# A change to a kernel

A Trainium2 kernel in Tile. Each change is traced through the code before it is run; then its result is given, and at the end why.

## The inputs

From the reference program:

~~~python
D_MODEL = 2048
BATCH = 1
SEQ = 512
DEPTH = 2
N_MIXERS = 2
N_FOX_LAYERS = (DEPTH + 1) // 2
N_RET_LAYERS = DEPTH // 2
FOX_HEAD_DIM = 128
FOX_HEADS = D_MODEL // FOX_HEAD_DIM
FOX_WIDTH = FOX_HEADS * FOX_HEAD_DIM
FOX_BLOCK = 128
FOX_IN_COLS = 4 * FOX_WIDTH + FOX_HEADS
RET_QK_DIM = 256
RET_HEADS = D_MODEL // RET_QK_DIM
RET_V_DIM = 2 * RET_QK_DIM
RET_QK_WIDTH = RET_HEADS * RET_QK_DIM
RET_V_WIDTH = RET_HEADS * RET_V_DIM
RET_CHUNK = 128
RET_IN_COLS = 2 * RET_QK_WIDTH + 2 * RET_V_WIDTH
ROPE_BASE = 10000.0
LN_EPS = 1e-5
GN_EPS = 1e-6
QK_EPS = 1e-6
DEEPNORM_ALPHA = (2.0 * DEPTH) ** 0.25
DEEPNORM_BETA = (8.0 * DEPTH) ** -0.25
kernel_name = "fox_retnet_interleaved_deepnorm"
_drawn_inputs = setup_inputs
def setup_inputs(seed: int = 0) -> dict:
    key = jax.random.key(seed)
    ks = jax.random.split(key, 10)
    std_in = D_MODEL ** -0.5
    fox_col_scale = jnp.ones((FOX_IN_COLS,), jnp.float32).at[2 * FOX_WIDTH:3 * FOX_WIDTH].set(DEEPNORM_BETA)
    ret_col_scale = jnp.ones((RET_IN_COLS,), jnp.float32).at[
        2 * RET_QK_WIDTH:2 * RET_QK_WIDTH + RET_V_WIDTH].set(DEEPNORM_BETA)
    x = jax.random.normal(ks[0], (BATCH, SEQ, D_MODEL), jnp.float32)
    fox_w_in = jax.random.normal(ks[1], (N_FOX_LAYERS, D_MODEL, FOX_IN_COLS), jnp.float32) * std_in * fox_col_scale
    fox_b_f = 3.0 + 0.5 * jax.random.normal(ks[2], (N_FOX_LAYERS, FOX_HEADS), jnp.float32)
    fox_q_gain = 1.0 + 0.02 * jax.random.normal(ks[3], (N_FOX_LAYERS, FOX_HEAD_DIM), jnp.float32)
    fox_k_gain = 1.0 + 0.02 * jax.random.normal(ks[4], (N_FOX_LAYERS, FOX_HEAD_DIM), jnp.float32)
    fox_w_out = (jax.random.normal(ks[5], (N_FOX_LAYERS, FOX_WIDTH, D_MODEL), jnp.float32)
                 * (FOX_WIDTH ** -0.5) * DEEPNORM_BETA)
    ret_w_in = jax.random.normal(ks[6], (N_RET_LAYERS, D_MODEL, RET_IN_COLS), jnp.float32) * std_in * ret_col_scale
    ret_w_out = (jax.random.normal(ks[7], (N_RET_LAYERS, RET_V_WIDTH, D_MODEL), jnp.float32)
                 * (RET_V_WIDTH ** -0.5) * DEEPNORM_BETA)
    ln_gain = 1.0 + 0.02 * jax.random.normal(ks[8], (DEPTH, D_MODEL), jnp.float32)
    ln_bias = 0.02 * jax.random.normal(ks[9], (DEPTH, D_MODEL), jnp.float32)
    return {"x": x, "fox_w_in": fox_w_in, "fox_b_f": fox_b_f, "fox_q_gain": fox_q_gain,
            "fox_k_gain": fox_k_gain, "fox_w_out": fox_w_out, "ret_w_in": ret_w_in,
            "ret_w_out": ret_w_out, "ln_gain": ln_gain, "ln_bias": ln_bias}
def setup_inputs(seed=0):
    import zlib
    import numpy as np
    out = dict(_drawn_inputs(seed))
    spreads = {}
    factors = {'fox_b_f': 55.256, 'fox_q_gain': 31.324, 'fox_k_gain': 87.062}
    for name, (base, spread) in spreads.items():
        noise = np.random.default_rng([zlib.crc32(name.encode()), seed]).standard_normal(out[name].shape)
        drawn = base * np.exp(spread * noise) if base else spread * noise
        out[name] = __import__('jax').numpy.asarray(drawn.astype(out[name].dtype))
    for name, factor in factors.items():
        out[name] = (out[name] * factor).astype(out[name].dtype)
    return out
~~~

## The kernel

This version passes the check below. Parts that the changes do not touch are left out, as marked.

~~~python
from contextlib import ExitStack
from functools import partial
import numpy as np
import concourse.bass as bass
import concourse.tile as tile
from concourse import mybir
from concourse.masks import make_identity, make_causal_mask
from concourse._compat import with_exitstack
F32 = mybir.dt.float32
F32R = mybir.dt.float32r
I32 = mybir.dt.int32
AF = mybir.ActivationFunctionType
ALU = mybir.AluOpType
P = 128
D = 2048
S = 512
KT = D // P
ST = S // P
FH = 16
RH = 8
# ... lines 21 to 23 left out
ALPHA = 4.0 ** 0.25
# ... lines 25 to 27 left out
HOME = {"a11": ("f0", "f1"), "s1": ("f2", "f3"), "a12": ("f4", "f5"), "s2": ("f6", "f7"), "s4": ("f8", "f9"),
# ... lines 29 to 32 left out
        at = [(c + p.startswith("+"), p.strip("+"), c) for c in range(n) for p in g]
# ... lines 34 to 37 left out
ORDER = (("p1", "+p5"), ("p6",), ("p3", "p7"), ("p2", "p4"))
EARLY = (("p1",), ("p5",), ("p2", "p6"), ("p3",), ("p7",), ("p4",))
BOTH = [(k, n, c, m) for k in (1, 2) for c in range(2) for n in range(2) for m in range(2)]
EACH = [[(k, n, c, m) for k in (1, 2) for c in range(2) for n in range(2)] for m in range(2)]
EACH_N = [[(k, n, c, m) for k in (1, 2) for n in range(2) for c in range(4)] for m in range(2)]
HELD = ([(1, 0, c, m) for c in range(4) for m in range(2)] + [(1, 1, c, 0) for c in range(4)]
# ... lines 44 to 52 left out
def dve(n):
    return 0.067 + n / 960
def act(n):
    return 0.06 + n / 1120
class Order:
    def __init__(self):
        self.free = dict(RINGS)
        self.later = []
        self.now = 0
        self.tasks = []
        self.debt = [0.0, 0.0]
        self.line = []
        self.at = self.loaded = self.added = self.split = 0
    def take(self, ring):
        assert self.free[ring] > 0, ring
        self.free[ring] -= 1
    def give(self, ring, after=0):
        if after:
            self.later.append((self.now + after, ring))
        else:
            self.free[ring] += 1
# ... lines 74 to 78 left out
    def spawn(self, steps, rank=2):
        task = dict(steps=steps, last=self.now - 1, rank=rank)
        try:
            task["need"] = next(steps)
        except StopIteration:
            return
        at = sum(t["rank"] <= rank for t in self.tasks)
        self.tasks.insert(at, task)
    def step(self, forced=False, rank=2):
# ... lines 88 to 91 left out
    def each(self, forced, rank):
        went = False
        for task in list(self.tasks):
# ... lines 95 to 97 left out
            if self.now < task["last"] + n.get("wait", 1) or not n.get("until", lambda: True)():
# ... lines 99 to 113 left out
    time = 0.0
# ... lines 115 to 124 left out
        block.at = len(self.line)
# ... lines 126 to 136 left out
    def slot(self):
# ... lines 138 to 140 left out
        self.time = 2.72 if self.line[i].u.wide else 2.88
# ... lines 142 to 153 left out
        while self.loaded < min(i + 9, n) and all(self.free[r] >= k for r, k in self.line[self.loaded].rings().items()):
# ... lines 155 to 157 left out
        self.require(b.ready)
        b.multiply()
        self.most = (LIMIT[0], 2.4) if b.p == "p6" and b.last else LIMIT
        self.step()
        self.at += 1
    def split_one(self):
# ... lines 164 to 166 left out
        self.require(b.ready)
# ... lines 168 to 171 left out
def need(dve=0.0, act=0.0, pe=0.0, wait=1, until=lambda: True, **rings):
    return dict(dve=dve, act=act, pe=pe, wait=wait, until=until, rings=rings)
@with_exitstack
def trunk(ctx: ExitStack, tc: tile.TileContext, xq, x, fb_f, columns, wf_in, narrow, wide, ln_g, ln_b, rot, decay,
          out):
    nc = tc.nc
    home = dict(HOME)
    pool = ctx.enter_context(tc.tile_pool(name="sb", bufs=1))
    psum = ctx.enter_context(tc.tile_pool(name="ps", bufs=1, space=bass.MemoryType.PSUM))
    dram = ctx.enter_context(tc.tile_pool(name="dr", bufs=1, space=bass.MemoryType.DRAM))
    o = Order()
    spawn, take, give, free, require = o.spawn, o.take, o.give, o.free, o.require
# ... lines 184 to 189 left out
    def tmp(name):
        take("tmp")
# ... lines 192 to 194 left out
    def mmp():
        take("mmp")
# ... lines 197 to 204 left out
    take("mmp")
# ... lines 206 to 215 left out
    def rsqrt_steps(dst, src, n, scale, eps, steps=True):
        h = pool.tile([P, n], F32, name="rsq_h", tag=f"rsq_h{n}")
        t = pool.tile([P, n], F32, name="rsq_t", tag=f"rsq_t{n}")
        nc.vector.tensor_scalar(h, src, 0.5 * scale, 0.5 * eps, op0=ALU.mult, op1=ALU.add)
        nc.vector.tensor_scalar(t.bitcast(I32), h.bitcast(I32), 1, None, op0=ALU.logical_shift_right)
        nc.vector.tensor_scalar(dst.bitcast(I32), t.bitcast(I32), -1.0, float(0x5EF759DF - 2 ** 31),
                                op0=ALU.mult, op1=ALU.add)
        for i in range(3):
            if i == 1 and steps:
                yield need(dve=1.2, wait=0)
            nc.vector.tensor_mul(t, dst, dst)
            nc.vector.tensor_mul(t, t, h)
            nc.vector.scalar_tensor_tensor(dst, t, 1.5, dst, op0=ALU.subtract, op1=ALU.mult)
    def split(src, h, l):
        nc.scalar.activation(h, src, AF.Copy)
        nc.vector.tensor_sub(l, src, f32(h))
    def mm3(ps, a, b, start, stop):
        nc.tensor.matmul(ps, a[0], b[0], start=start, stop=False, skip_group_check=True)
        nc.tensor.matmul(ps, a[0], b[1], start=False, stop=False, skip_group_check=True)
        nc.tensor.matmul(ps, a[1], b[0], start=False, stop=stop, skip_group_check=True)
    forms, ready = {}, {}
# ... lines 237 to 242 stand in the diff
            ready[name].update(range(k0, k1))
    banks = ["b0", "b1", "b2"]
    stock, whose = ["st0", "st1", "st2"], {}
    room = []
    def split_room():
        room.append(pool.tile([P, 2, 1024], F32, name="room", tag="g2"))
        stock.append("room")
        give("st")
        give("y0")
    def join_room():
        yield need(until=lambda: "room" in stock and free["y0"])
        stock.remove("room")
        take("st")
        take("y0")
        give("g2")
    def in_room(i, shape):
        n = int(np.prod(shape[1:]))
        letters = "abcd"[:len(shape) - 1]
        cut = dict(zip(letters, shape[1:]))
        return room[0][:, i, :n].rearrange(f"p ({' '.join(letters)}) -> p {' '.join(letters)}", **cut)
    def new_raw(shape):
        require(lambda: free["st"])
        take("st")
        tag = stock.pop(0)
        t = in_room(1, shape) if tag == "room" else pool.tile(shape, F32, name="w_raw", tag=tag)
        whose[id(t)] = tag, t
        return t
    def end_raw(t):
        stock.append(whose.pop(id(t))[0])
        give("st")
    class Unit:
        def __init__(self, w, n, sink, rows=True, u2="k0", p1="k0"):
            self.w, self.n, self.sink, self.rows, self.u2, self.p1 = w, n, sink, rows, u2, p1
            self.wide = w is wide
            self.shape = [P, 2, 512] if self.wide else [P, 4, 256]
# ... lines 278 to 285 left out
        def accumulator(self, b):
# ... lines 287 to 289 left out
            require(lambda: free[self.tags[b]])
            take(self.tags[b])
            t = psum.tile([P, 2, 512], F32, name="acc", tag=self.tags[b])
            return t if self.wide else t[:, 0].rearrange("p (e n) -> p e n", e=2)
        def leave(self, b):
            give(self.tags[b])
        def keep(self, what, bank):
            n = self.shape[2]
            if self.wide or what == "u2":
                tag = {"p1": self.p1, "p2": "k0", "p5": "k1"}.get(what, self.u2) if self.wide else self.u2
# ... lines 300 to 306 stand in the diff
            else:
                tag = "k1"
                if what == "p1":
                    require(lambda: free[tag])
                    take(tag)
                    self.p15 = pool.tile([P, 2, 2, n], F32, name="p15", tag=tag)
                    self.p15_users = 2
                t = self.p15[:, int(what == "p5")]
            self.kept[what] = t, tag
            nc.scalar.activation(t, self.bank[bank], AF.Copy)
            o.debt[1] += act(2 * n)
        def hand(self, m, n, what):
            t, tag = self.kept[what]
            def done(after=0):
                if not self.wide and what != "u2":
# ... lines 322 to 325 left out
            self.sink(m, n, t, done)
        def after(self, p):
            b, k = self.bank, self.kept
            cost = dve(2 * self.shape[2])
            if p == "p2" and "p1" not in k:
                self.keep("p2", "y")
                self.leave("y")
            elif p == "p1" and "p2" in k:
# ... lines 334 to 336 left out
            elif p == "p1":
                self.keep("p1", "x")
            if p == "p5":
                self.keep("p5", "z")
                if self.early:
                    self.sum_ahead()
            if p == "p6":
                self.keep("u2", "x")
            if p == "p2" and "p1" in k:
                nc.vector.tensor_add(k["p1"][0], b["y"], k["p1"][0])
                o.debt[0] += cost
                self.leave("y")
                self.hand(0, 0, "p1")
            if p == "p3":
                nc.vector.tensor_sub(k["u2"][0], b["z"], k["u2"][0])
                o.debt[0] += cost
                self.leave("z")
                self.hand(0, 1, "u2")
            if p == "p7":
                nc.vector.tensor_sub(k["p5"][0], k["p5"][0], b["x"])
                o.debt[0] += cost
                self.hand(1, 1, "p5")
                if self.early:
                    self.sink(1, 0, b["x"], lambda: self.leave("x"), part=0)
            if p == "p4" and not self.early:
                self.sink(1, 0, b["x"], lambda after=0: self.leave("x"))
            if p == "p4" and self.early and not self.last:
                self.sink(1, 0, b["y"], lambda: self.leave("y"), part=1)
        def sum_ahead(self):
            for i in range(2):
                t = pool.tile([P, 2, 2, 512], F32, name="v_sum", tag=home["s1"][i])
                for c in range(2):
                    self.summed["p7", 2 * i + c] = t[:, c]
            def steps():
                for c in range(4):
                    d = self.summed["p7", c].rearrange("p a b -> p (a b)")
                    yield need()
                    nc.sync.dma_start(d, self.source("12", c))
                    yield need()
                    nc.gpsimd.dma_start(d, self.source("22", c), accum_op=ALU.add)
            spawn(steps(), 0)
        def run(self, order=ORDER, then={}, leaves=False, last=False):
            self.early = order is EARLY
            self.leaves, self.last = leaves, last
            order = blocks_of(self.blocks, *order)
            for i, (p, c) in enumerate(order):
                shares = i + 1 < len(order) and order[i + 1] == (SHARES.get(p), c)
                shared = i > 0 and order[i - 1] == ({"p7": "p3", "p4": "p2"}.get(p), c)
                e = (0,) if last and p == "p4" else (0, 1)
                o.push(Block(self, p, c, e, shares, shared, then.get(i), then.get(p)))
            for c in range(4 if last else 0):
                o.push(Block(self, "p4", c, (1,), False, False, None, None))
    class Block:
        before = None
# ... lines 391 to 424 left out
        def add(self):
            u, p, c = self.u, self.p, self.c
            if p in ("p2", "p3") and self.shares:
                u.lent[p, c] = self.t
            if p == "p7" and not self.sums:
                other = u.lent.pop(("p3", c))
                nc.vector.tensor_add(self.t, self.t, other)
                end_raw(other)
            elif p in ("p5", "p6", "p4") and not self.sums:
                t = u.lent.pop(("p2", c)) if self.shared else self.t
                nc.vector.tensor_add(u.chain[c], u.chain[c], t)
                end_raw(t)
            else:
                return 0.0
            return 1.14
# ... lines 440 to 466 left out
        def ready(self):
            n = self.u.shape[1]
            return ready.get(FORM[self.p], set()).issuperset(range(n * self.c, n * self.c + n))
        def multiply(self):
# ... lines 471 to 473 left out
            new = u.left[p] == u.blocks and (p in ("p1", "p2", "p5") or b == "y")
# ... lines 475 to 493 left out
    def multiply(u, bank, a, w, c, new, end, es=(0, 1)):
# ... lines 495 to 503 left out
    class Plain:
        def __init__(self, w, n, sink, tags, rows=True, kind="a"):
# ... lines 506 to 511 left out
        def run(self, order, then={}, before={}, ahead={}):
            for i, b in enumerate(order):
                same = last if i and order[i - 1][:3] == b[:3] else None
                last = PlainBlock(self, *b, same, then.get(i), before.get(i), ahead.get(i))
                o.push(last)
        def left_half(self):
            return all(self.left[1, n] <= self.blocks for n in range(2))
        def accumulator(self, m, n):
# ... lines 520 to 522 left out
            if self.wide or m not in self.pair:
# ... lines 524 to 526 left out
                self.pair[at] = psum.tile([P, 2, 512], F32, name="acc", tag=tag)
# ... lines 528 to 535 left out
    class PlainBlock:
# ... lines 537 to 544 left out
        def load(self):
            if self.ahead:
                self.ahead()
            if not self.same:
                self.t = new_raw(self.u.shape)
                nc.sync.dma_start(self.t.rearrange("p a b -> p (a b)"), self.u.w[self.u.n, self.n, self.k - 1, self.c])
        def add(self):
            return 0.0
        def split(self):
# ... lines 554 to 558 left out
            end_raw(self.t)
            return True
        def ready(self):
            n = self.u.shape[1]
            return ready.get(f"{self.u.kind}{self.m + 1}{self.k}", set()).issuperset(range(n * self.c, n * self.c + n))
        def multiply(self):
            u, at = self.u, (self.m, self.n)
            new = u.left[at] == 2 * u.blocks
            if new:
                u.bank[at] = u.accumulator(*at)
            u.left[at] -= 1
            multiply(u, u.bank[at], forms[f"{u.kind}{self.m + 1}{self.k}"], self.w, self.c, new, u.left[at] == 0)
        def finish(self):
            at = self.m, self.n
            if self.u.left[at] == 0 and at in self.u.bank:
                self.u.sink(*at, self.u.bank.pop(at), lambda after=0: self.u.leave(*at))
            if self.then:
                self.then()
    aq = {}
    def new_quarters(m):
        for q, t in (("11", home["s4"][0]), ("12", home["s4"][1])) if m == 0 else (("21", "g0"), ("22", "g2")):
            aq[q] = raw8(t)
            if m:
                take(t)
    there = set()
    def combine(rest, plain):
        cut = lambda q, c: aq[q][:, 4 * c:4 * c + 4]
        for q in ("21", "22") if rest else ():
            for c in range(2):
                yield need(dve=1.14, act=0.97, until=lambda: (q, c) in there)
                if c == 0:
                    new_form("a" + q)
                split_form("a" + q, cut(q, c), 4 * c, 4 * c + 4)
        yield need(g1=1)
        take("g1")
        t = raw8("g1")
        t = t[:, :4], t[:, 4:]
        for name in ("s1", "s2"):
            for c in range(2):
                yield need(dve=1.14, until=lambda: {("21", c), ("22", c)} <= there)
                if c == 0:
                    new_form(name)
                if name == "s1":
# ... lines 602 to 605 left out
                split_form(name, t[c], 4 * c, 4 * c + 4)
            if name == "s1":
# ... lines 608 to 613 left out
        new_form("s4")
        for c in range(2):
            yield need(dve=1.14, act=0.97)
            split_form("s4", t[c], 4 * c, 4 * c + 4)
        give("g1")
        yield need(until=plain.left_half)
        new_form("s3")
        for c in range(2):
            yield need(dve=1.14, act=0.97)
            split_form("s3", cut("21", c), 4 * c, 4 * c + 4)
        give("g0")
    values = [dram.tile([P, ST, 512], F32, name=f"values{g}") for g in range(4)]
    gates = [dram.tile([P, ST, 512], F32, name=f"gates{g}") for g in range(4)]
    yf = [{f: dram.tile([P, 8, 256] if i == 0 else [P, 2, 8, P], F32, name=f"y_{f}{i}")
           for f in (("a11", "a12", "a21", "a22") if i == 0 else FORM.values())} for i in range(3)]
    z_norm = [dram.tile([P, D], F32, name=f"z_norm{s}") for s in range(ST)]
    z_res = {(s, c): dram.tile([P, 512], F32, name=f"z_res{s}{c}") for s in range(ST) for c in range(4)}
    z_half = {(s, c): dram.tile([P, 512], F32, name=f"z_half{s}{c}") for s in range(ST) for c in range(4)}
    given = [0, 0]
    def give_forms(i, half, m, at, y, ny):
# ... lines 634 to 672 stand in the diff
            yield need(act=0.97)
            nc.scalar.activation(t, tile, AF.Tanh, scale=0.5)
            yield need(dve=1.14)
            nc.vector.scalar_tensor_tensor(t, t, 1.0, tile, op0=ALU.add, op1=ALU.mult)
            return
        for e in range(2):
            yield need(act=0.5, mmp=1)
            th = mmp()
            nc.scalar.activation(th, t[:, e], AF.Tanh, scale=0.5)
            yield need(dve=0.6)
            nc.vector.scalar_tensor_tensor(t[:, e], th, 1.0, t[:, e], op0=ALU.add, op1=ALU.mult)
            give("mmp")
    def load_x(q, c, parts=1):
        for i in range(parts):
            n = 1024 // parts
            t = aq[q][:, 4 * c:4 * c + 4].rearrange("p a b -> p (a b)")
            nc.sync.dma_start(t[:, i * n:i * n + n], xq[int(q[0]) - 1, int(q[1]) - 1, c, :, i * n:i * n + n])
    def split_x(q, c, parts=1):
        if c == 0:
            new_form("a" + q)
        for i in range(parts):
            k = 4 * c + 4 // parts * i, 4 * c + 4 // parts * (i + 1)
            split_form("a" + q, aq[q][:, k[0]:k[1]], *k)
        there.add((q, c))
    fox = dict(heads=0, norms=0)
    def forget():
        yield need(tmp=2)
# ... lines 700 to 703 left out
        yield need(dve=2.0, act=0.8, wait=4, until=lambda: len(ready.get("a22", ())) == 8 and free["g2"])
# ... lines 705 to 707 left out
        take("g2")
        parts = []
        wp = pool.tile([P, 2, 24, FH], F32R, name="wf_parts", tag="g2")
        for src, n, at in ((wf, KT, 0), (ws, 8, KT)):
            t = [wp[:, i, at:at + n] for i in range(2)]
            split(src, *t)
            parts += [[p[:, k:k + 8] for p in t] for k in range(0, n, 8)]
        give("tmp")
        give("tmp")
        ps = None
        for m, pair in enumerate(((("a11", parts[0]), ("a12", parts[1])), (("s1", parts[0]), ("a22", parts[2])))):
            yield need(pe=5.6, mmp=1 - m)
            ps = ps if m else mmp()
            for i, (f, w) in enumerate(pair):
# ... lines 722 to 726 left out
        yield need(act=2.0, dve=0.6)
# ... lines 728 to 731 left out
        nc.vector.tensor_scalar(u, a, 1.0, None, op0=ALU.add)
        yield need(act=0.6, dve=1.2)
        nc.scalar.activation(c, u, AF.Ln)
        nc.vector.tensor_scalar(u, u, -1.0, None, op0=ALU.add)
        nc.vector.tensor_sub(a, a, u)
        yield need(dve=2.0)
# ... lines 738 to 752 left out
    class Pair:
        def __init__(self, i):
# ... lines 755 to 758 left out
            self.tags = HOME["s2"] if i == 7 else ("g0", "g1")
            spare = HOME["s1"][0], HOME["s4"][0]
            self.room = {6: (("d0", "g2"), spare), 7: (HOME["a11"], ("d0", "g2"))}.get(i, [("d0", "g2")] * 2)
        def take(self, m, n, tile, done):
            def copy():
                yield need(act=0.5, until=lambda: self.raw or free["in0"] and free["in1"])
                if self.raw is None:
                    take("in0")
                    take("in1")
                    self.raw = [pool.tile([P, 2, 512], F32, name="qk_raw", tag=f"in{i}") for i in range(2)]
                    self.ss = pool.tile([P, ST, 4], F32, name="rms_ss", tag="rms_ss", bufs=2)
                nc.scalar.activation(self.raw[m][:, :, n * 256:(n + 1) * 256], tile, AF.Copy)
                yield need(act=1.2)
                for e in range(2):
                    for h in range(2):
                        v = tile[:, e, h * P:(h + 1) * P]
                        nc.scalar.activation(v, v, AF.Square, accum_out=self.ss[:, 2 * m + e, 2 * n + h:2 * n + h + 1])
                done()
                self.have += 1
            spawn(copy(), 0)
        def normed(self):
# ... lines 780 to 805 left out
            while s < ST or last is not None:
                yield need(act=0.75, dve=0.7, pe=0.45, until=lambda: last is not None or free["mmp"])
                new = None
                if s < ST and free["mmp"]:
                    new = s
# ... lines 811 to 821 left out
        def head(self, i):
# ... lines 823 to 830 left out
            yield need(wait=3, until=lambda: fox["norms"] > self.i and fox["heads"] == head)
# ... lines 832 to 969 left out
            if i:
                fox["heads"] = max(fox["heads"], head + 1)
            yield need(mmp=1, pe=2.1, wait=2)
            ps = mmp()
            for k in range(ST):
                nc.tensor.matmul(ps[:, k * P:], vh[:, k], pT[:, k, k * P:], start=k == 0, stop=k == ST - 1)
# ... lines 976 to 982 left out
            for s in range(ST):
# ... lines 984 to 989 left out
            if head >= 12:
                yield need(dve=0.8, act=0.8, until=lambda: fox.get("late"))
                for m in range(2):
                    split_form(f"a{m + 1}2", y[:, None, ts[m]], head - 8, head - 7)
                give("tmp")
            else:
                for m in range(2):
                    nc.gpsimd.dma_start(yf[0][f"a{m + 1}{head // 8 + 1}"][:, head % 8], y[:, ts[m]])
                give("tmp", 3)
            given[0] += 1
    def gate_and_value(g):
        def sink(m, n, tile, done):
            dst = (gates, values)[n][g][:, 2 * m:2 * m + 2]
            def store():
                t = tile
                if n == 0 and m == 1:
                    yield need(k2=1)
                    take("k2")
                    t = pool.tile([P, 2, 512], F32, name="gate", tag="k2")
                if n == 0:
                    yield from silu_twice(t, tile)
# ... lines 1011 to 1013 left out
                if n == 0 and m == 1:
                    give("k2", 3)
# ... lines 1016 to 1020 left out
            else:
                spawn(store(), 0)
        return sink
    pairs = [Pair(i) for i in range(8)]
    qk = [Unit(narrow, i, p.take) for i, p in enumerate(pairs)]
    vg = [Unit(wide, g, gate_and_value(g), u2="k2") for g in range(4)]
    new_quarters(0)
    new_quarters(1)
    def core(i):
        spawn(pairs[i].normed())
        for j in range(2):
            spawn(pairs[i].head(j))
    first = Plain(narrow, 0, pairs[0].take, lambda: banks[:2])
    spawn(combine(False, first), 1)
    ahead, before = {}, {}
    for i, (k, n, c, m) in enumerate(BOTH):
        if n == 0:
            part = f"{m + 1}{k}", c, 2 if i == 0 else 1
            ahead[i], before[i] = partial(load_x, *part), partial(split_x, *part)
    first.run(BOTH, then={len(BOTH) - 1: lambda: (spawn(forget()), core(0))}, before=before, ahead=ahead)
    vg[0].run(FIRST + REST)
    for i in range(1, 7):
# ... lines 1043 to 1049 stand in the diff
        ready["a11"] = ready["a21"] = set()
# ... lines 1051 to 1079 stand in the diff
        return a, b
    Plain(narrow, 7, pairs[7].take, two_banks, kind="x").run(
        BOTH, then={len(BOTH) // 2 - 1: fetch("a21"), len(BOTH) - 1: late})
    zt = {}
    st = {}
    quarters = dict.fromkeys(range(ST), 0)
    def z_part(s, u):
        m, e = s // 2, s % 2
        if (u, m) == (1, 1):
            return zt[u, s]
        return zt[u, m][:, e]
    def z_tags(u, m):
        return ("in0", "in1") if (u, m) == (1, 1) else (f"g{2 * u + m}",)
    def z_new(u, m):
        for e, t in enumerate(z_tags(u, m)):
            take(t)
# ... lines 1096 to 1102 left out
    def loads_of(src, u, order, held):
        got = {}
        def steps():
            for m, n in ORDERS[order]:
                for e in range(2):
                    yield need(tmp=1, until=lambda: len(got) < held and given[0] == FH)
                    t = tmp("z_in")
                    nc.sync.dma_start(t, src(2 * m + e, 2 * u + n))
                    got[m, n, e] = t, o.now
        return got, steps
    def add_z(u, scale, src, order, held=3):
        got, steps = loads_of(src, u, order, held)
        def sink(m, n, tile, done, part=None, es=(0, 1)):
            def add():
                have = lambda: (u, m) in zt or (u, 2 * m) in zt
                if not have():
                    yield need(until=lambda: have() or all(free[t] for t in z_tags(u, m)))
                if not have():
                    z_new(u, m)
                for e in es:
                    s = 2 * m + e
                    if part != 1:
                        yield need(dve=1.2, until=lambda: (m, n, e) in got and o.now - got[m, n, e][1] >= 2)
                        z = z_part(s, u)[:, n * 512:(n + 1) * 512]
                        t, _ = got.pop((m, n, e))
                        if scale == 1:
                            nc.vector.tensor_add(z, t, tile[:, e])
                        else:
                            nc.vector.scalar_tensor_tensor(z, t, scale, tile[:, e], op0=ALU.mult, op1=ALU.add)
                        give("tmp")
                    else:
                        yield need(dve=1.2)
                        z = z_part(s, u)[:, n * 512:(n + 1) * 512]
                        nc.vector.tensor_add(z, z, tile[:, e])
                    if part != 0:
                        if s not in st:
                            st[s] = pool.tile([P, 4, 6], F32, name="ln_st", tag=f"ln_st{s}")
                        nc.vector.bn_stats(st[s][:, 2 * u + n], z)
                        quarters[s] += 1
                done()
            spawn(add(), 0)
        return sink, steps
    def ln_factors(*blocks):
        k = len(blocks)
        mv = pool.tile([P, 2, 2], F32, name="ln_mv", tag="ln_mv", bufs=2)[:, :k]
        for e, s in enumerate(blocks):
            nc.vector.bn_aggr(mv[:, e], st.pop(s))
# ... lines 1150 to 1154 left out
    def to_columns(m):
        yield need(dve=2.6, until=lambda: quarters[2 * m] == quarters[2 * m + 1] == 4)
# ... lines 1157 to 1170 left out
        if m == 0:
            new_quarters(0)
            new_form("a11")
            new_form("a12")
        else:
            yield need(g0=1, g2=1)
            new_quarters(1)
        turns = [(2 * m + e, c) for c in ((0, 1, 2, 3) if m == 0 else (0, 2, 1, 3)) for e in range(2)]
        ps, i, last, made = {}, 0, None, []
        while i < 8 or last is not None or made:
            yield need(dve=(0 if last is None else 0.35) + 0.6 * len(made), act=(0 if last is None else 0.9) + 0.5 * len(made),
                       pe=0.45, until=lambda: last is not None or made or free["mmp"])
            new = None
            if i < 8 and free["mmp"]:
                new = i
# ... lines 1186 to 1191 left out
            for j in made:
# ... lines 1193 to 1195 left out
                split_form(f"a1{c // 2 + 1}", aq[f"1{c // 2 + 1}"][:, k:k + 4, es], k, k + 4, es, s % 2 == 1)
            made = []
            if last is not None:
# ... lines 1199 to 1201 left out
                for j in range(4):
                    k = c * 4 + j
                    g, b = cols[:, 2 + k:3 + k], cols[:, 2 + KT + k:3 + KT + k]
                    if j == 1:
                        nc.vector.tensor_scalar(d[:, j], ps[last][:, j], g, b, op0=ALU.mult, op1=ALU.add)
# ... lines 1207 to 1210 left out
                    made.append(last)
                elif s % 2:
                    there.add((f"2{c // 2 + 1}", c % 2))
            last = new
        for u in range(2):
            for t in z_tags(u, m):
                give(t, 2)
            for key in ((u, m), (u, 2 * m), (u, 2 * m + 1)) if (u, m) == (1, 1) else ((u, m),):
                zt.pop(key, None)
    x_rows = lambda s, c: x[s * P:(s + 1) * P, c * 512:(c + 1) * 512]
# ... lines 1221 to 1229 stand in the diff
        return {(0, 0): a, (1, 0): b, (0, 1): c, (1, 1): a}
    sink, steps = add_z(0, ALPHA, x_rows, "plain", 2)
    Plain(wide, 4, sink, last_banks).run(
        HELD, then={8: lambda s=steps: spawn(s(), 1)})
    def each_banks():
        a, b, c = banks
# ... lines 1236 to 1242 stand in the diff
    INNER = [0, 512, 896, 1152]
    class Head:
        def __init__(self, h):
            self.h = h
            self.raw = self.v = None
            self.ends = [], []
            self.have = self.have_v = self.have_g = 0
            self.gates = {}
            self.attended = False
            if h == 0:
                self.qk_unit = Plain(narrow, 8, self.take_qk, lambda: [banks[0]] * 2, rows=False)
                self.vg_unit = Plain(wide, 6, self.first_vg,
                                     lambda: {(m, n): banks[1 + n] for m in range(2) for n in range(2)})
            else:
                self.qk_unit = Unit(narrow, 8 + h, self.take_qk, rows=False, u2="y0")
                self.vg_unit = Unit(wide, 6 + h, self.take_vg, u2="k2")
        def first_vg(self, m, n, tile, done):
            if m:
                return self.take_vg(m, n, tile, done)
            tag = ("k0", "k1")[n]
            def copy():
                yield need(act=0.97, **{tag: 1})
                take(tag)
# ... lines 1266 to 1269 left out
            spawn(copy(), 0)
        def take_qk(self, m, n, tile, done):
# ... lines 1272 to 1275 left out
            def copy():
                yield need(act=0.5, until=lambda: self.h or self.raw or free["in0"] and free["in1"])
                if not self.h and self.raw is None:
                    for i in range(2):
                        take(f"in{i}")
                    self.raw = [pool.tile([P, 2, 2, 256], F32, name="qk_raw", tag=f"in{i}") for i in range(2)]
                    self.ends = [[partial(give, f"in{i}")] for i in range(2)]
                to = self.raw[int(m != n)] if self.h == 0 else self.qk_unit.pair
                nc.scalar.activation(to[:, m], tile, AF.Copy)
                done()
                self.have += 1
            spawn(copy(), 0)
        def attend(self):
# ... lines 1289 to 1293 left out
            tags = ("k2",) if self.h == 0 else ("in0", "in1")
            tags_qk = ("g1", "g2") if self.h == 0 else ("g0", "g1")
            yield need(wait=3, until=lambda: self.have == 4 and all(free[t] for t in tags_qk + tags))
            for t in tags_qk + tags:
                take(t)
# ... lines 1299 to 1301 left out
            else:
                self.raw = self.qk_unit.p15, self.qk_unit.pair
            for j in range(2):
# ... lines 1305 to 1308 left out
                nc.vector.tensor_mul(a, raw, by_half(cos)[:, :, None, :].to_broadcast([P, 2, 2, 256]))
# ... lines 1310 to 1320 left out
                to = [t.rearrange("p e (s t) -> p s e t", s=4)[:, j::2] for t in qk]
                split(a, *to)
# ... lines 1323 to 1325 left out
            for t in ("d0", "in0", "in1"):
                take(t)
# ... lines 1328 to 1340 left out
            while i < ST or last:
                cost = sum(dve(n(k)) for _, k in last)
                yield need(dve=cost, act=sum(act(n(k)) for x, k in last if x == "split"), pe=1.2, wait=wait,
                           until=lambda: last or free["mmp"], tmp=sum(x == "decay" for x, _ in last))
                wait = 1
                new = []
# ... lines 1347 to 1369 left out
        def take_vg(self, m, n, tile, done):
# ... lines 1371 to 1383 left out
            def value():
                yield need(dve=1.14, act=0.97,
                           until=lambda: self.v or self.attended and free["g0"] and free["g1"])
                if self.v is None:
                    take("g0")
                    take("g1")
                    self.v = sb8("v_h", "g0", F32R), sb8("v_l", "g1", F32R)
# ... lines 1391 to 1393 left out
            spawn(value() if n else gate(), 0)
        def retain(self):
            yield need(until=lambda: self.have_v == 2 and self.have_g == 2 and self.attended)
            g = [self.gates[q // 2][:, q % 2] for q in range(ST)]
# ... lines 1398 to 1400 left out
            while q < ST or last is not None:
                yield need(dve=0 if last is None else 1.45, pe=0.7 * q, until=lambda: last is not None or free["mmp"])
                new = None
                if q < ST and free["mmp"]:
                    new = q
# ... lines 1406 to 1420 left out
                last = new
            for t in ("in0", "in1", "g0", "g1"):
                give(t)
            for i in range(2):
# ... lines 1425 to 1428 left out
                yield from rsqrt_steps(r[i], var, 2, 1.0, GN_EPS)
                nc.vector.tensor_scalar(r[i], r[i], 0.5, None, op0=ALU.mult)
            ps = {}
            for t in range(ST + 2):
                yield need(act=0.5 * (t < ST) + 0.97 * (t > 1), pe=0.45, tmp=2 * (t > 1), mmp=int(0 < t <= ST))
                if 0 < t <= ST:
# ... lines 1435 to 1448 left out
                if t < ST:
# ... lines 1450 to 1452 left out
                if t == 4:
                    give("k2")
            given[1] = self.h + 1
    def residual(c, s):
        cs = slice(c * 512, (c + 1) * 512)
        yield need(tmp=3)
        t, g, b = (tmp(n) for n in ("z_in", "ln_g", "ln_b"))
        nc.sync.dma_start(t, z_norm[s][:, cs])
        for v, src in ((g, ln_g), (b, ln_b)):
            nc.sync.dma_start(v, src[0:1, cs].to_broadcast([P, 512]))
        yield need(dve=0.6, wait=3)
        nc.vector.scalar_tensor_tensor(t, t, ALPHA, g, op0=ALU.mult, op1=ALU.mult)
        give("tmp")
        yield need(dve=0.6)
        nc.vector.scalar_tensor_tensor(t, b, ALPHA, t, op0=ALU.mult, op1=ALU.add)
        nc.gpsimd.dma_start(z_res[s, c], t)
        give("tmp")
        give("tmp", 3)
    heads = [Head(h) for h in range(RH)]
    first = heads[0]
    first.qk_unit.run(EACH[0], then={0: lambda: spawn(combine(True, first.vg_unit), 1)})
    first.vg_unit.run(EACH_N[0])
# ... lines 1475 to 1482 stand in the diff
    def add_half(u, held):
        got, steps = loads_of(lambda s, c: z_res[s, c], u, "order", held)
        def sink(m, n, tile, done):
            def add():
                for e in range(2):
                    yield need(dve=0.6, until=lambda: (m, n, e) in got and o.now - got[m, n, e][1] >= 2)
                    t, _ = got.pop((m, n, e))
                    nc.vector.tensor_add(t, t, tile[:, e])
                    nc.gpsimd.dma_start(z_half[2 * m + e, 2 * u + n], t)
                    give("tmp", 3)
                done()
# ... lines 1494 to 1502 stand in the diff
            gb.append(pool.tile([P, D], F32, name="ln_last", tag=home["a11"][i]))
        for c in range(4):
            cs = slice(c * 512, (c + 1) * 512)
            for t, src in zip(gb, (ln_g, ln_b)):
                yield need()
                nc.gpsimd.dma_start(t[:, cs], src[1:2, cs].to_broadcast([P, 512]))
    def biases_there():
        yield need()
        nc.gpsimd.dma_start(row_b[0:1, 0:1], bf[0:1, :])
        yield need(wait=4)
        nc.gpsimd.dma_start(bf[0:1, :], row_b[0:1, 0:1])
        yield need(wait=4)
# ... lines 1515 to 1526 left out
    def first_stores():
        yield need(dve=2.9, until=lambda: quarters[0] == quarters[1] == 4 and fox.get("biased"))
        mv, r, nb = factors(0, 1)
        for s in range(2):
            for c in (0, 2):
# ... lines 1532 to 1534 left out
                nc.gpsimd.dma_start(out[s * P:(s + 1) * P, cs], z, accum_op=ALU.add)
    def last_stores(s):
        yield need(dve=2.9, until=lambda: quarters[s] == 4)
        mv, r, nb = factors(s)
        for c in (0, 1, 3, 2):
# ... lines 1540 to 1545 left out
            else:
                nc.gpsimd.dma_start(out[s * P:(s + 1) * P, cs], z, accum_op=ALU.add)
    half = lambda s, c: z_half[s, c]
    spawn(join_room(), 0)
    sink, steps = add_z(0, 1, half, "order")
    Unit(wide, 16, sink, u2="k2").run(then={0: lambda s=steps: spawn(s(), 1)})
    sink, steps = add_z(1, 1, half, "early")
    Unit(wide, 17, sink, u2="k2").run(EARLY, then={0: lambda s=steps: (spawn(s(), 1), spawn(biases_there(), 0)), "p2": lambda: spawn(last_gains(), 0),
                                          "p3": lambda: [spawn(x) for x in (first_stores(), last_stores(2), last_stores(3))]}, last=True)
    o.flush()
    require(lambda: not o.tasks)
def tables():
# ... lines 1558 to 1560 left out
    lg = np.log1p(-np.exp2(-5.0 - np.arange(RH)))
# ... lines 1562 to 1564 left out
def kernel(x, fox_w_in, fox_b_f, fox_q_gain, fox_k_gain, fox_w_out, ret_w_in, ret_w_out, ln_gain, ln_bias):
    import concourse.bacc as bacc
    from concourse.bass_utils import run_bass_kernel_spmd
# ... lines 1568 to 1574 left out
    pair = lambda i: side(part(fin, 256 * i, 256), part(fin, D + 256 * i, 256))
    narrow = [pair(i) for i in range(8)]
    narrow += [side(part(rin, D + 256 * h, 256), part(rin, 256 * h, 256)) for h in range(RH)]
    wide = [side(part(fin, 3 * D + 512 * g, 512), part(fin, 2 * D + 512 * g, 512)) for g in range(4)]
    wide += [part(fout, 1024 * u, 1024) for u in range(2)]
    wide += [side(part(rin, 4 * D + 512 * h, 512), part(rin, 2 * D + 512 * h, 512)) for h in range(RH)]
    wide += [part(rout[i * D:(i + 1) * D], 1024 * u, 1024) for i in range(2) for u in range(2)]
    rot, dec = tables()
    columns = [np.asarray(a).reshape(-1, P).T for a in (fox_q_gain, fox_k_gain, ln_gain[0], ln_bias[0])]
    arrays = {
        "xq": x.reshape(2, 256, 2, 2, 4, P).transpose(0, 2, 3, 5, 4, 1).reshape(2, 2, 2, P, 1024), "x": x,
        "fb_f": fox_b_f, "columns": np.concatenate(columns, axis=1),
        "wf": fin[:, 4 * D:].reshape(KT, P, FH).transpose(1, 0, 2), "narrow": units(narrow, 256),
        "wide": units(wide, 512), "ln_g": ln_gain, "ln_b": ln_bias, "rot": rot, "decay": dec,
# ... lines 1589 to 1597 left out
~~~

## The check

Each version is built for the chip and then run in the instruction-level simulator with its race detector on. The run must end, and the outputs must be finite and agree with the reference within bounds. A version can fail by a data race, a semaphore race, a deadlock, NaN or inf, wrong values, a read of memory that it has not written, or a refusal by the build. The simulator fills memory that was never written with NaN and refuses most reads of bytes that still belong to an earlier tile. Tile gives a tile its slot at its first write; tiles of one tag take their slots in the order in which the code first writes them, while other ready work may be reordered; a deadlock over slots is found when the kernel is built.

## Change 1, to the kernel above

~~~diff
--- before.py
+++ after.py
@@ -237,6 +237,10 @@
     def new_form(name):
         forms[name] = [pool.tile([P, 8, 256], F32R, name=name, tag=t) for t in home[name]]
         ready[name] = set()
+    raw_forms = {}
+    def new_raw_form(name):
+        raw_forms[name] = pool.tile([P, 8, 256], F32, name="f_raw", tag=home[name][1])
+        ready[name] = set()
     def split_form(name, src, k0, k1, es=slice(None), whole=True):
         split(src, *(t[:, k0:k1, es] for t in forms[name]))
         if whole:
@@ -300,7 +304,7 @@
                 require(lambda: free[tag])
                 take(tag)
                 if tag == "y0":
-                    self.pair = in_room(0, [P, 2, 2, n])
+                    self.pair = in_room(0, [P, 1 if self.wide else 2, 2, n])
                     t = self.pair[:, 0]
                 else:
                     t = pool.tile([P, 2, n], F32, name=what, tag=tag)
@@ -634,39 +638,39 @@
         for f, sign, more in GIVES[half, m]:
             kw = dict(accum_op=ALU.add) if more else {}
             nc.gpsimd.dma_start(yf[i][f][at], y if sign > 0 else ny, **kw)
-    def fetch_form(i, name, tags, at=0, to=8, new=True):
-        step = 8 if tags[0][0] == "g" else 4
-        for c in range(at, to, step):
-            n = min(step, to - c)
-            heads = 4 * i if i else c + n + (0 if name in ("a11", "a21", "s3") else 8)
-            is_free = lambda t: free[t] > int(t == "st")
-            yield need(until=lambda: given[i > 0] >= heads and any(is_free(t) for t in tags))
-            if c == 0 and new:
-                new_form(name)
-            tag = next(t for t in tags if is_free(t))
-            if tag == "st":
-                t = new_raw([P, n, 256])
-            else:
-                take(tag)
-                t = in_room(0, [P, n, 256]) if tag == "y0" else pool.tile([P, n, 256], F32, name="y_raw", tag=tag)
-            if i == 0:
-                nc.sync.dma_start(t, yf[i][name][:, c:c + n])
-            else:
-                for e in range(2):
-                    nc.sync.dma_start(t[:, :, e * P:(e + 1) * P], yf[i][name][:, e, c:c + n])
-            for k in range(0, n, 4):
-                m = min(4, n - k)
-                yield need(dve=dve(m * 256), act=act(m * 256), wait=0 if k else 3)
-                split_form(name, t[:, k:k + m], c + k, c + k + m)
-            if tag == "st":
-                end_raw(t)
-            else:
-                give(tag)
-    def fetch_forms(i, names, tags, to=8):
-        for n in names:
-            yield from fetch_form(i, n, tags, 0, to)
-    def fetch_while(i, tags):
-        take = lambda *names: lambda: spawn(fetch_forms(i, names, tags))
+    def fetch_half(name, tags):
+        yield need(until=lambda: given[0] >= 12 and any(free[t] for t in tags))
+        tag = next(t for t in tags if free[t])
+        take(tag)
+        t = pool.tile([P, 4, 256], F32, name="y_raw", tag=tag)
+        nc.sync.dma_start(t, yf[0][name][:, :4])
+        yield need(dve=1.14, act=0.97, wait=4)
+        split_form(name, t, 0, 4)
+        give(tag)
+    def fetch_forms(i, names):
+        parts = [(n, c) for n in names for c in (0, 4)]
+        at = {}
+        def loads():
+            for n, c in parts:
+                heads = 4 * i if i else c + 4 + (0 if n in ("a11", "a21", "s3") else 8)
+                yield need(wait=2, until=lambda: given[i > 0] >= heads)
+                if c == 0:
+                    new_raw_form(n)
+                t = raw_forms[n][:, c:c + 4]
+                if i == 0:
+                    nc.sync.dma_start(t, yf[i][n][:, c:c + 4])
+                else:
+                    for e in range(2):
+                        nc.sync.dma_start(t[:, :, e * P:(e + 1) * P], yf[i][n][:, e, c:c + 4])
+                at[n, c] = o.now
+        spawn(loads(), 0)
+        for n, c in parts:
+            yield need(dve=1.14, act=0.97, until=lambda: (n, c) in at and o.now - at[n, c] >= 4)
+            if c == 0:
+                new_form(n)
+            split_form(n, raw_forms[n][:, c:c + 4], c, c + 4)
+    def fetch_while(i):
+        take = lambda *names: lambda: spawn(fetch_forms(i, names))
         return {"p5": take("a11", "s1"), "p6": take("s2"), "p7": take("s4", "s3"), "p4": take("a12", "a22")}
     def silu_twice(t, tile):
         if t is not tile:
@@ -1043,7 +1047,7 @@
         qk[i].run(then={"p4": partial(core, i), **({"p7": lambda: other_homes()} if i == 6 else {})})
         if i in (1, 3, 5):
             vg[(i + 1) // 2].run()
-    fetch = lambda *names: lambda: spawn(fetch_forms(0, names, ("k2", "k0", "k1")))
+    fetch = lambda *names: lambda: spawn(fetch_forms(0, names))
     def other_homes():
         for q in ("11", "12", "22"):
             forms["x" + q], ready["x" + q] = forms["a" + q], set(range(8))
@@ -1051,29 +1055,24 @@
         home.update(x21=home["s3"], a11=(HOME["s1"][1], HOME["s4"][1]), s1=(HOME["s1"][0], HOME["a11"][0]),
                     s4=(HOME["s4"][0], HOME["a11"][1]))
         def again():
+            new_raw_form("x21")
+            t = raw_forms["x21"]
             for c in range(2):
-                tags = "k2", "k0", "k1"
-                yield need(until=lambda: any(free[t] for t in tags))
-                tag = next(t for t in tags if free[t])
-                take(tag)
-                t = pool.tile([P, 4, 256], F32, name="x_raw", tag=tag)
-                nc.sync.dma_start(t.rearrange("p a b -> p (a b)"), xq[1, 0, c])
-                yield need(dve=1.14, act=0.97, wait=3)
+                nc.sync.dma_start(t[:, 4 * c:4 * c + 4].rearrange("p a b -> p (a b)"), xq[1, 0, c])
+            for c in range(2):
+                yield need(dve=1.14, act=0.97, wait=1 if c else 3)
                 if c == 0:
                     new_form("x21")
-                split_form("x21", t, 4 * c, 4 * c + 4)
-                give(tag)
+                split_form("x21", t[:, 4 * c:4 * c + 4], 4 * c, 4 * c + 4)
             fetch("a11")()
         spawn(again(), 1)
     def late():
         for name in ("a12", "a22"):
             new_form(name)
         fox["late"] = True
-        def steps():
-            for name in ("a12", "a22"):
-                yield from fetch_form(0, name, ("k0", "k1", "k2"), 0, 4, False)
         core(7)
-        spawn(steps())
+        for name in ("a12", "a22"):
+            spawn(fetch_half(name, ("k0", "k1", "k2")))
     def two_banks():
         a, b, c = banks
         banks[:] = c, a, b
@@ -1221,9 +1220,9 @@
     row_b = dram.tile([1, D], F32, name="row_b")
     def biases():
         nc.gpsimd.dma_start(row_b, ln_b[1:2, :])
-        for s in range(ST):
-            yield need(wait=3)
-            nc.gpsimd.dma_start(out[s * P:(s + 1) * P, :], row_b[0:1, :].to_broadcast([P, D]))
+        for s in range(8):
+            yield need(wait=12)
+            nc.gpsimd.dma_start(out[s * 64:(s + 1) * 64, :], row_b[0:1, :].to_broadcast([64, D]))
     def last_banks():
         a, b, c = banks
         banks[:] = b, c, a
@@ -1236,7 +1235,6 @@
         banks[:] = b, c, a
         return {(0, 0): a, (0, 1): b, (1, 0): c, (1, 1): a}
     sink, steps = add_z(1, ALPHA, x_rows, "each")
-    spawn(biases())
     unit = Plain(wide, 5, sink, each_banks)
     unit.run(EACH_N[0], then={0: lambda s=steps: spawn(s(), 1), 15: lambda: spawn(to_columns(0), 1)})
     unit.run(EACH_N[1], then={15: lambda: (there.clear(), spawn(to_columns(1), 1))})
@@ -1475,8 +1473,10 @@
     first.qk_unit.run(EACH[1], then={len(EACH[1]) - 1: lambda: spawn(first.attend())})
     first.vg_unit.run(EACH_N[1], then={len(EACH_N[1]) - 1: lambda: spawn(first.retain())})
     for h in heads[1:]:
+        if h.h == 2:
+            spawn(biases())
         h.qk_unit.run(then={"p3": lambda h=h: spawn(h.attend())})
-        then = fetch_while(1, ("y0", "st")) if h.h == RH - 1 else {}
+        then = fetch_while(1) if h.h == RH - 1 else {}
         last = then.get("p4", lambda: None)
         h.vg_unit.run(leaves=h.h == RH - 1,
                       then={**then, "p4": lambda h=h, last=last: (spawn(h.retain()), last())})
@@ -1494,9 +1494,9 @@
             spawn(add(), 0)
         return sink, steps
     sink, steps = add_half(0, 2)
-    Unit(wide, 14, sink, u2="in1", p1="in0").run(then={"p6": lambda s=steps: spawn(s(), 1)})
+    Unit(wide, 14, sink, u2="in1", p1="y0").run(then={"p6": lambda s=steps: spawn(s(), 1)})
     sink, steps = add_half(1, 2)
-    Unit(wide, 15, sink, u2="k2").run(leaves=True, then={0: lambda s=steps: spawn(s(), 1), **fetch_while(2, ("g0", "g1"))})
+    Unit(wide, 15, sink, u2="k2").run(leaves=True, then={0: lambda s=steps: spawn(s(), 1), **fetch_while(2)})
     gb = []
     def last_gains():
         for i in range(2):
~~~

### Trace

1. Hunks in the diff's order.
 - `new_raw_form`: one F32 tile `f_raw` [P, 8, 256], 8 KiB per partition, under tag `home[name][1]`; it resets `ready[name]`.
 - `keep`: the `y0` view becomes [P, 1, 2, n] for a wide unit.
 - `fetch_form`, `fetch_forms`, `fetch_while`: rewritten as `fetch_half` (staging tile on k0/k1/k2) and a new `fetch_forms` that loads into `f_raw` and splits from it.
 - `fetch`: drops its tag list.
 - `again`: x21 is loaded into `f_raw` instead of a k tile.
 - `late`: two `fetch_half` tasks.
 - `biases`: eight 64-row stores instead of four 128-row stores, now spawned at head 2.
 - `fetch_while(1)` and `fetch_while(2)` lose their tags; unit 14 takes `p1="y0"`.

2. `keep`, with unit 14. Here n = 512, so the old shape [P, 2, 2, 512] would be 2048 floats, while `room` is [P, 2, 1024] and `room[0][:, i, :n]` holds 1024. The new shape [P, 1, 2, 512] gives n = 1024 in `in_room`, with letters "abc" and cut a=1, b=2, c=512. The slice `[:, 0:1024]` fits exactly, and `self.pair[:, 0]` is [P, 2, 512], the shape of a wide bank. For the narrow units the shape is still [P, 2, 2, 256], also 1024 floats. `require(lambda: free[tag])` and `take(tag)` precede the view. The shape question closes.

3. `biases`: row ranges s*64 to (s+1)*64 for s = 0..7 cover 0..511, each row once. The source `row_b[0:1, :].to_broadcast([64, D])` repeats a source, which the Trainium skill's DMA page permits, and destinations do not overlap. `row_b` is written by `nc.gpsimd.dma_start(row_b, ln_b[1:2, :])` and read afterwards through the same DRAM tile, so Tile records the dependency. The accumulating stores to `out` wait on `fox.get("biased")`, whose setting lies in lines left out; nothing printed decides against it.

4. `fetch_half`: for "a12" and "a22", heads 8..11 have been stored when `given[0] >= 12`. It takes a free k tag, loads `yf[0][name][:, :4]`, splits to columns 0..3 and gives the tag back. `late` calls `new_form` for both names before spawning, so `forms[name]` exists. Columns 4..7 come from heads 12..15 through `split_form(..., head - 8, head - 7)`. The source tag (k) differs from the destination tags (`home["a12"]`, `home["a22"]`). This staging is separate from its result, and it closes.

5. The closures of `fetch_forms`. `loads` rebinds n and c only after its condition has passed, and `until` is evaluated while the generator is suspended, so each condition sees its own pair. The consumer waits for `(n, c) in at`, then four slots. `new_raw_form(n)` runs at c = 0 before the first load, so `raw_forms[n]` has an owner. For names ("a11", "s1") the parts are (a11,0), (a11,4), (s1,0), (s1,4); each half is written by its own DMAs before its split in code order. No unwritten read arises here.

6. The slots of `again`, the first user reached (spawned from `other_homes` at p7 of unit 6). `home.update(x21=home["s3"], ...)` makes the two tags of x21 those of s3; call them A and B. The pool is `tc.tile_pool(name="sb", bufs=1)`, and neither `new_form` nor `new_raw_form` passes `bufs`. So B has one slot.
 - `new_raw_form("x21")` makes R under `home[name][1]` = B.
 - Two DMAs write R[:, 0:4] and R[:, 4:8]. The first write gives R the slot of B, once the earlier s3 tile is released.
 - At c = 0, `new_form("x21")` executes `[pool.tile([P, 8, 256], F32R, name=name, tag=t) for t in home[name]]`: H under A, and L under B.
 - `split_form("x21", t[:, 0:4], 0, 4)` calls `split(src, h, l)`: `nc.scalar.activation(h, src, AF.Copy)` writes H[:, 0:4] from R[:, 0:4]; `nc.vector.tensor_sub(l, src, f32(h))` writes L[:, 0:4] and reads R[:, 0:4].

7. Question: is the tile object L the same as R, so that this is an ordinary in-place subtraction? No. `new_form` calls `pool.tile` again, and R stays in `raw_forms`. L is a second tile with the same tag, and the only slot of that tag belongs to R. Identical addresses would make an elementwise in-place result correct arithmetically, but ownership goes by tile.

8. When can L get the slot? L's first write is the `tensor_sub` of c = 0. It needs R released, and a release depends on all accessors of R. Those accessors are the two DMAs, the two activations and both `tensor_sub` instructions, including the very instruction that makes L's first write. That instruction therefore waits for a release that waits for it.

9. Could a scheduler that lets a last reader hand its slot over in the same instruction escape this? At c = 0 the read of R[:, 4:8] by the c = 1 split is still to come. That second `tensor_sub` writes L[:, 4:8], and so needs L's slot in turn. With c = 0 held, c = 1 cannot reach L either. Freedom to reorder helps nothing: either `tensor_sub`, if first, would write L while R has an outstanding reader. The cycle holds on every schedule.

10. The same pattern with other names. For a11 the update gives (HOME s1[1], HOME s4[1]), so `f_raw` sits on HOME s4[1] and its low part L on the same tag. For s1 both sit on HOME a11[0]. Every name passed through `fetch_forms`, i = 0, 1 and 2, meets the cycle of step 8. The removed code staged in k, `st`, `y0` or g tags, apart from `home[name]`, so it had no such overlap.

11. Could the python-side `Order` stop first? The f tags are not in the `take` calls printed for `new_form`, so the bookkeeping sees no conflict, and tracing can proceed to the scheduling of slots.

12. Weighing. The view of step 2 and the stores of step 3 show no fault. The certain fault is that raw tile and low half share a single-slot tag while one instruction reads the first and makes the second's first write. It is met first at x21, when the build allocates slots, before any value is computed. A stale read would need the slot to be handed over early, which the release rule excludes. The forecast is a slot deadlock found during the build.

Verdict before the run: it deadlocks (chance of passing: 6 in 100).

### Result

The version deadlocked.

~~~text
DeadlockException: Deadlock detected!
Tile x21_7042 (needed by I-7044, InstTensorTensor from kernel.py::231) is waiting for a slot of tag 'f11' of pool 'sb' (bufs=1); all of that tag's slots are held by f_raw_6939.
Tile w_raw_7077 (needed by I-7078, InstDMACopy from kernel.py::554) is waiting for a slot of tag 'st1' of pool 'sb' (bufs=1); all of that tag's slots are held by w_raw_6879.
Tile acc_7115 (needed by I-7116, InstMatmult from kernel.py::233) is waiting for a slot of tag 'b2' of pool 'ps' (bufs=1); all of that tag's slots are held by acc_6949.
If the tiles on a line above must be live at the same time, raise bufs= for their tag or give some of them another tag.
  line 1594, in kernel: with tile.TileContext(nc) as tc:
~~~

## Trying a fix

Step 8 found this fault. `x21_7042` is L; I-7044, the line 231 subtraction, needs its 'f11' slot while reading holder `f_raw_6939`. The `st1` and `b2` lines are likely queued behind it. One tile must serve as raw and low part, in `again` and in step 10's `fetch_forms`.

~~~diff
--- before.py
+++ after.py
@@ -235,6 +235,9 @@
         nc.tensor.matmul(ps, a[1], b[0], start=False, stop=stop, skip_group_check=True)
     forms, ready = {}, {}
-    def new_form(name):
-        forms[name] = [pool.tile([P, 8, 256], F32R, name=name, tag=t) for t in home[name]]
+    def new_form(name, raw=False):
+        high, low = home[name]
+        forms[name] = [pool.tile([P, 8, 256], F32R, name=name, tag=high),
+                       raw_forms[name].bitcast(F32R) if raw else
+                       pool.tile([P, 8, 256], F32R, name=name, tag=low)]
         ready[name] = set()
     raw_forms = {}
@@ -668,5 +671,5 @@
             yield need(dve=1.14, act=0.97, until=lambda: (n, c) in at and o.now - at[n, c] >= 4)
             if c == 0:
-                new_form(n)
+                new_form(n, True)
             split_form(n, raw_forms[n][:, c:c + 4], c, c + 4)
     def fetch_while(i):
@@ -1063,5 +1066,5 @@
                 yield need(dve=1.14, act=0.97, wait=1 if c else 3)
                 if c == 0:
-                    new_form("x21")
+                    new_form("x21", True)
                 split_form("x21", t[:, 4 * c:4 * c + 4], 4 * c, 4 * c + 4)
             fetch("a11")()
~~~

The low part becomes an F32R view of `f_raw`, so no second slot is asked for. Each `tensor_sub` reads and writes the same elements at the same positions, after the activation has read them, and each half is split once. Space does not grow. `late`, `combine` and `to_columns` keep separate low tiles by default. The risks are left-out users of `forms` that dislike a bitcast view, and a later slot or ordering fault hidden by this one; both look modest. Chance of passing: 84 in 100.

The patched version was refused by the build.

~~~text
DOES NOT COMPILE: [INTERNAL_ERROR] [NCC_INLA001] Unhandled exception with message: === BIR verification failed ===
Reason: Instruction output is consumed by FP32r matmult I-7117 but is not rounded to FP32r
Instruction: I-6940
Opcode: DMACopy
Instruction Source: (DMACopy: I-6940)Source Kernel "kernel:"File "kernel.py",line 1064
Output index: 0
Argument AP:
Access Pattern: [[2048,128],[1,1024]]
Offset: 0
Memory Location: {f_raw_6939}@SB<0,92480>(128x8192)#Internal DebugInfo: <f_raw_6939||[128, 8, 256]>
[cut]
~~~

### A second try, on top of the first

The slot cycle is gone; the first patch fell short on number format. The message names I-6940, the line 1064 DMA of `again`, writing 1024 F32 values into `f_raw_6939`, whose memory matmul I-7117 reads as FP32r. The later `tensor_sub` rewrites every element, but the build still refuses the unrounded writer. A rounding DMA would discard the bits that the low part must hold. For x21, raw data and low part therefore need different tiles, and step 8 excludes two tiles under one `home[name]` tag. `fetch_forms` too uses one tile for both. A repair must supply staging elsewhere. `tmp` tiles hold 512 floats, two form columns, and leave `y0` to unit 14. `residual` needs three, so the ring has at least three; `add_z` for unit 16 may hold three while forms are pending, so it gets two.

~~~diff
--- before.py
+++ after.py
@@ -235,13 +235,6 @@
         nc.tensor.matmul(ps, a[1], b[0], start=False, stop=stop, skip_group_check=True)
     forms, ready = {}, {}
-    def new_form(name, raw=False):
-        high, low = home[name]
-        forms[name] = [pool.tile([P, 8, 256], F32R, name=name, tag=high),
-                       raw_forms[name].bitcast(F32R) if raw else
-                       pool.tile([P, 8, 256], F32R, name=name, tag=low)]
-        ready[name] = set()
-    raw_forms = {}
-    def new_raw_form(name):
-        raw_forms[name] = pool.tile([P, 8, 256], F32, name="f_raw", tag=home[name][1])
+    def new_form(name):
+        forms[name] = [pool.tile([P, 8, 256], F32R, name=name, tag=t) for t in home[name]]
         ready[name] = set()
     def split_form(name, src, k0, k1, es=slice(None), whole=True):
@@ -652,25 +645,18 @@
         give(tag)
     def fetch_forms(i, names):
-        parts = [(n, c) for n in names for c in (0, 4)]
-        at = {}
-        def loads():
-            for n, c in parts:
-                heads = 4 * i if i else c + 4 + (0 if n in ("a11", "a21", "s3") else 8)
-                yield need(wait=2, until=lambda: given[i > 0] >= heads)
-                if c == 0:
-                    new_raw_form(n)
-                t = raw_forms[n][:, c:c + 4]
-                if i == 0:
-                    nc.sync.dma_start(t, yf[i][n][:, c:c + 4])
-                else:
-                    for e in range(2):
-                        nc.sync.dma_start(t[:, :, e * P:(e + 1) * P], yf[i][n][:, e, c:c + 4])
-                at[n, c] = o.now
-        spawn(loads(), 0)
-        for n, c in parts:
-            yield need(dve=1.14, act=0.97, until=lambda: (n, c) in at and o.now - at[n, c] >= 4)
+        for n, c in [(n, c) for n in names for c in range(0, 8, 2)]:
+            heads = 4 * i if i else c // 4 * 4 + 4 + (0 if n in ("a11", "a21", "s3") else 8)
+            yield need(tmp=1, until=lambda: given[i > 0] >= heads)
             if c == 0:
-                new_form(n, True)
-            split_form(n, raw_forms[n][:, c:c + 4], c, c + 4)
+                new_form(n)
+            t = tmp("y_raw").rearrange("p (a b) -> p a b", a=2)
+            if i == 0:
+                nc.sync.dma_start(t, yf[i][n][:, c:c + 2])
+            else:
+                for e in range(2):
+                    nc.sync.dma_start(t[:, :, e * P:(e + 1) * P], yf[i][n][:, e, c:c + 2])
+            yield need(dve=0.6, act=0.5, wait=3)
+            split_form(n, t, c, c + 2)
+            give("tmp")
     def fetch_while(i):
         take = lambda *names: lambda: spawn(fetch_forms(i, names))
@@ -1059,13 +1045,13 @@
                     s4=(HOME["s4"][0], HOME["a11"][1]))
         def again():
-            new_raw_form("x21")
-            t = raw_forms["x21"]
-            for c in range(2):
-                nc.sync.dma_start(t[:, 4 * c:4 * c + 4].rearrange("p a b -> p (a b)"), xq[1, 0, c])
-            for c in range(2):
-                yield need(dve=1.14, act=0.97, wait=1 if c else 3)
+            for c in range(4):
+                yield need(tmp=1)
+                t = tmp("x_raw")
+                nc.sync.dma_start(t, xq[1, 0, c // 2, :, c % 2 * 512:c % 2 * 512 + 512])
+                yield need(dve=0.6, act=0.5, wait=3)
                 if c == 0:
-                    new_form("x21", True)
-                split_form("x21", t[:, 4 * c:4 * c + 4], 4 * c, 4 * c + 4)
+                    new_form("x21")
+                split_form("x21", t.rearrange("p (a b) -> p a b", a=2), 2 * c, 2 * c + 2)
+                give("tmp")
             fetch("a11")()
         spawn(again(), 1)
@@ -1551,5 +1537,5 @@
     half = lambda s, c: z_half[s, c]
     spawn(join_room(), 0)
-    sink, steps = add_z(0, 1, half, "order")
+    sink, steps = add_z(0, 1, half, "order", 2)
     Unit(wide, 16, sink, u2="k2").run(then={0: lambda s=steps: spawn(s(), 1)})
     sink, steps = add_z(1, 1, half, "early")
~~~

Each piece is loaded into a separate F32 `tmp` tile, so only `activation` and `tensor_sub` write the F32R forms, and neither source shares a slot with its result. Four pieces of two columns cover columns 0 to 7. The new risk is the `tmp` ring: heads 12 and 13 likely hold two tiles until `late`, and loads for sums hold two, leaving at least one. Its size and tile shape stand in left-out lines, as does any limit on forced waiting, so confidence is moderate. Chance of passing: 66 in 100.

The patched version passed the check.

The run confirms that separate `tmp` staging cures the fault for the check; the patched version was not run on a chip. It gives up staging in `home[name][1]` and the task `loads`, which issued loads ahead of the splits. "must serve" in the first cause is false: separate tiles passed. "loads for sums hold two" is false for units 5 and 17, where `held=3` applies. The ring's size stayed a guess at left-out lines, and the `add_z` limit, tested only with the rest, is unproven.

## Why change 1 failed

With `bufs=1`, a tile gets its slot at its first write, and the earlier tile gives it up after its last accessor. An instruction that reads the holder and first writes its successor can never start. `new_raw_form` set this up. Before the change, `x_raw` stood in a k tag apart from `home["x21"]`.

The run of the first patch showed a rule of the build: a raw F32 load from a kernel input (here `xq`) into a tile that an FP32r matmul reads is refused as not rounded to FP32r, here even though `tensor_sub` rewrites every element. Raw data loaded straight from a kernel input and its low part thus need separate tiles in separate slots.

On a chip. The build stops while the instructions are being ordered, so no program exists and nothing reaches a chip.

On a chip. The build stops while the instructions are being ordered, so no program exists and nothing reaches a chip.

The trace in hindsight. The forecast was right. Steps 6 to 8 decided it, and the run bears them out.

Step 10 holds by the code: `fetch_forms` is called with i = 0 by `fetch`, and by `fetch_while` with 1 and 2, and each name's `f_raw` and low half share `home[name][1]`. The first message shows the cycle for x21 alone. The tags of step 10 for a11 and s1 agree with `home.update`. The patched version moves the staging of all these names to `tmp`.

Step 3 goes beyond the printed code in "The accumulating stores to `out` wait on `fox.get("biased")`": the condition of `first_stores` has it, but the one printed for `last_stores` is only `quarters[s] == 4`, and lines 1540 to 1545 are left out. This has no bearing on the deadlock. The result settles the doubt of step 11: ordering of slots was reached.

To carry over. When a change moves a staging tile onto a tag, check whether an instruction that reads it also makes the first write of another tile of that tag with `bufs=1`, or can run only after that first write; identical addresses do not help, because the slot goes by tile. Nor does one tile for both, where a raw F32 load from a kernel input writes a tile that an FP32r matmul reads.
